# A change to a kernel

A Trainium2 kernel in Tile for eight cores. Each change is traced through the code before it is run; then its result is given, and at the end why.

## The inputs

From the reference program:

~~~python
D_MODEL = 1024
BATCH = 1
SEQ = 1024
DEPTH = 1
GRID_W = 64
MEM_LEN = 256
BRANCH_W = D_MODEL // 2
N_BRANCH = 3
DN_HEADS = 4
DN_HEAD_DIM = BRANCH_W // DN_HEADS
DN_CHUNK = 64
CONV_W = 5
CONV_PAD = CONV_W // 2
ATT_HEADS = 8
ATT_KV_HEADS = 2
ATT_GROUP = ATT_HEADS // ATT_KV_HEADS
ATT_HEAD_DIM = BRANCH_W // ATT_HEADS
ROPE_AXIS_DIM = ATT_HEAD_DIM // 2
ROPE_PAIRS = ROPE_AXIS_DIM // 2
ROPE_THETA = 10000.0
Q_BLOCK = 128
X_HEADS = 4
X_HEAD_DIM = BRANCH_W // X_HEADS
D_FF = 4 * D_MODEL
EPS = 1e-6
DN_QKV_COLS = 3 * BRANCH_W
DN_Z_COLS = BRANCH_W
DN_BETA_COLS = 2 * DN_HEADS
DN_ALPHA_COLS = 2 * DN_HEADS
ATT_Q_COLS = ATT_HEADS * ATT_HEAD_DIM
ATT_KV_COLS = ATT_KV_HEADS * ATT_HEAD_DIM
X_Q_COLS = X_HEADS * X_HEAD_DIM
GATE_COLS = N_BRANCH * D_MODEL
IN_SPLITS = (DN_QKV_COLS, DN_Z_COLS, DN_BETA_COLS, DN_ALPHA_COLS, ATT_Q_COLS, ATT_KV_COLS, ATT_KV_COLS, X_Q_COLS, GATE_COLS)
IN_COLS = sum(IN_SPLITS)
~~~

## The kernel

This version passes the check below.

~~~python
import numpy as np
import ml_dtypes
import concourse.bass as bass
from concourse import mybir
from concourse.libnrt import PhysicalAddress, get_dma_mask_from_physical, logical_to_physical_core_id
F32 = mybir.dt.float32
BF = mybir.dt.bfloat16
ACT = mybir.ActivationFunctionType
ALU = mybir.AluOpType
AX = mybir.AxisListType
GROUPS = [list(range(8))]
EPS = 1e-6
def input_shard_spec():
    return {}
def _tables():
    bf = ml_dtypes.bfloat16
    p = np.arange(128)
    eye = np.eye(128, dtype=np.float32)
    rev = eye[::-1].copy()
    le = (p[:, None] <= p[None, :]).astype(np.float32)
    gt = (p[:, None] > p[None, :]).astype(np.float32)
    ones = np.ones((128, 128), np.float32)
    neg = np.where(p[None, :] < p[:, None], -30000.0, 0.0).astype(np.float32)
    masks = []
    b = 1
    while b < 128:
        m = (((p[:, None] // b) % 2 == 1) & (p[None, :] // b == p[:, None] // b - 1)).astype(np.float32)
        masks.append(m)
        b *= 2
    cb = np.concatenate([eye, rev, ones, le, gt, np.tile(neg, (1, 4))] + masks, axis=1).astype(bf)
    cf = np.concatenate([le, gt, ones, eye], axis=1).astype(np.float32)
    inv = 10000.0 ** (-np.arange(16, dtype=np.float64) / 16)
    rope = np.zeros((2, 128, 2, 8, 64), np.float32)
    for d in range(2):
        t = np.arange(1024) if d == 0 else 1023 - np.arange(1024)
        ang = np.stack([(t // 64)[:, None] * inv, (t % 64)[:, None] * inv], 1)
        c, s = np.cos(ang), np.sin(ang)
        cc = np.stack([c, c], 2).reshape(1024, 64)
        ss = np.stack([s, -s], 2).reshape(1024, 64)
        rope[d, :, 0] = cc.reshape(8, 128, 64).transpose(1, 0, 2)
        rope[d, :, 1] = ss.reshape(8, 128, 64).transpose(1, 0, 2)
    perm = np.stack([eye, rev]).astype(bf)
    z = np.zeros_like(eye)
    xsel = np.stack([np.concatenate([eye, z], 1), np.concatenate([z, rev], 1)]).astype(bf)
    flag = np.array([[0.0], [1.0]], np.float32)
    return cb, cf, rope.reshape(2, 128, 1024), perm, xsel, flag
def blk(j):
    return slice(j * 128, (j + 1) * 128)
def flat(ap):
    return ap.rearrange("p a b -> p (a b)")
def tri(ap, a):
    return ap.rearrange("p (a b) -> p a b", a=a)
def kernel(tc, ins, outs):
    nc = tc.nc
    out = outs[0]
    x, mem, w_in = ins["x"], ins["mem"], ins["w_in"]
    cb_d, cf_d, rope_d, perm_d, xsel_d, flag_d = [nc.inline_tensor(t, name=n) for t, n in zip(_tables(), ["tcb", "tcf", "trope", "tperm", "txsel", "tflag"])]
    pid = nc.partition_id()
    dr = pid % 2
    hd = pid // 2
    left, right = "left", "right"
    def pool(name, side, **kw):
        with tc.using_default_side(side):
            cm = tc.sbuf_pool(name=name, **kw)
            return cm, cm.__enter__()
    cst_cm, cst = pool("cst", left, bufs=1)
    wst_cm, wst = pool("wst", left, bufs=5)
    p1w_cm, p1w = pool("p1w", right, bufs=1)
    wA, wB, wC = [p1w.tile([128, 4, 1024], BF, tag=t, bufs=1, name=t) for t in ("wA", "wB", "wC")]
    p1b_cm, p1b = pool("p1b", right, bufs=1)
    p1a_cm, p1a = pool("p1a", left, bufs=1)
    ps_cm = tc.psum_pool(name="ps", bufs=1)
    ps = ps_cm.__enter__()
    def PM(nm, dt=F32):
        return ps.tile([128, 512 if dt == F32 else 1024], dt, tag="mm", bufs=4, name=nm)
    def PF(nm, dt=F32):
        return ps.tile([128, 512 if dt == F32 else 1024], dt, tag="fl", bufs=4, name=nm)
    mm = nc.tensor.matmul
    tp = nc.tensor.transpose
    tt = nc.vector.tensor_tensor
    stt = nc.vector.scalar_tensor_tensor
    ts = nc.vector.tensor_scalar
    act = nc.scalar.activation
    gtt = nc.gpsimd.tensor_tensor
    def row8(ap):
        return ap.unsqueeze(1).to_broadcast([128, 8, 128])
    def col(ap, n=8, m=128):
        return ap.unsqueeze(2).to_broadcast([128, n, m])
    one1 = cst.tile([1, 2], F32, name="one1")
    nc.vector.memset(one1[:], 1.0)
    act(one1[:, 1:2], one1[:, 0:1], ACT.Sqrt)
    perm = cst.tile([128, 128], BF, name="perm")
    nc.sync.dma_start(out=perm[:], in_=perm_d[bass.ds(dr, 1), :, :].rearrange("o p f -> p (o f)"))
    cb = cst.tile([128, 2048], BF, name="cb")
    ident, revI, ones_b = cb[:, 0:128], cb[:, 128:256], cb[:, 256:384]
    ULb, UGb = cb[:, 384:512], cb[:, 512:640]
    neg4 = cb[:, 640:1152]
    def lmask(l):
        return cb[:, 1152 + 128 * l:1280 + 128 * l]
    qr = p1a.tile([128, 16, 64], BF, name="qr")
    dgr = p1a.tile([128, 2, 5, 128], BF, tag="f4", bufs=5, name="dgr")
    ksq = p1a.tile([128, 2, 512], BF, tag="sq", bufs=2, name="ksq")
    wqkv = [p1a.tile([128, 8, 128], BF, name="wqkv%d" % i) for i in range(3)]
    pc = p1a.tile([128, 3, 516], BF, name="pc")
    diag = p1a.tile([128, 3, 5, 128], BF, name="diag")
    xT = p1a.tile([128, 8, 1024], BF, name="xT")
    R = p1a.tile([128, 514], F32, name="R")
    wxq = p1a.tile([128, 8, 128], BF, name="wxq")
    rows = p1a.tile([39, 128], BF, name="rows")
    for i, nm in enumerate(("mix_norm_w", "mem_norm_w", "ffn_norm_w")):
        nc.scalar.dma_start(out=rows[8 * i:8 * i + 8, :], in_=ins[nm][0, :].rearrange("(k p) -> k p", p=128))
    for i in range(3):
        nc.gpsimd.dma_start(out=rows[24 + 5 * i:29 + 5 * i, :], in_=ins["dn_conv_w"][0, :, bass.ds(hd * 128 + 512 * i, 128)])
    scb = cst.tile([128, 2], BF, name="scb")
    scal = cst.tile([128, 4], F32, name="scal")
    nc.scalar.dma_start(out=scb[:, 0:1], in_=ins["dn_a_log"][0, bass.ds(dr, 1), bass.ds(hd, 1)].to_broadcast([128, 1]))
    nc.scalar.dma_start(out=scb[:, 1:2], in_=ins["dn_dt_bias"][0, bass.ds(dr, 1), bass.ds(hd, 1)].to_broadcast([128, 1]))
    nc.scalar.dma_start(out=scal[:, 0:1], in_=flag_d[bass.ds(dr, 1), :].to_broadcast([128, 1]))
    qkw = cst.tile([128, 2, 64], F32, name="qkw")
    nc.gpsimd.dma_start(out=qkw[:, 0], in_=ins["q_norm_w"][0:1, :].to_broadcast([128, 64]))
    nc.gpsimd.dma_start(out=qkw[:, 1], in_=ins["k_norm_w"][0:1, :].to_broadcast([128, 64]))
    def wcols(c0, n):
        return w_in[0, :, bass.ds(c0, n)].rearrange("(k p) c -> p k c", p=128)
    xts = []
    xbig = [wst.tile([128, 4, 1024], BF, tag="w", name="xt") for _ in range(2)]
    for j in range(8):
        t = xbig[j // 4][:, j % 4]
        nc.sync.dma_start(out=t, in_=x[0, bass.ds((j + dr * (7 - 2 * j)) * 128, 128), :])
        xts.append(t)
        if j == 1:
            nc.sync.dma_start(out=cb[:, 0:384], in_=cb_d[:, 0:384])
        if j == 4:
            nc.sync.dma_start(out=wqkv[1][:], in_=wcols(hd * 128 + 512, 128))
    watt = p1a.tile([128, 8, 194], BF, name="watt")
    nc.sync.dma_start(out=watt[:, :, 0:64], in_=wcols(pid * 64 + 2064, 64))
    nc.sync.dma_start(out=watt[:, :, 64:128], in_=wcols((pid // 4) * 64 + 2576, 64))
    nc.sync.dma_start(out=watt[:, :, 128:192], in_=wcols((pid // 4) * 64 + 2704, 64))
    nc.sync.dma_start(out=watt[:, :, 192:193], in_=wcols(dr * 4 + hd + 2048, 1), allow_slow_non_contiguous=True)
    nc.sync.dma_start(out=watt[:, :, 193:194], in_=wcols(dr * 4 + hd + 2056, 1), allow_slow_non_contiguous=True)
    cf = cst.tile([128, 512], F32, name="cf")
    nc.sync.dma_start(out=cf[:], in_=cf_d[:, :])
    U_le, U_gt, ones_f, ident_f = [cf[:, blk(i)] for i in range(4)]
    nc.sync.dma_start(out=cb[:, 384:2048], in_=cb_d[:, 384:2048])
    rope = p1a.tile([128, 2, 8, 64], F32, name="rope")
    xown = cst.tile([128, 1024], BF, name="xown")
    nc.sync.dma_start(out=xown[:], in_=x[0, bass.ds(pid * 128, 128), :])
    mts = [p1b.tile([128, 1024], BF, tag="memt", bufs=2, name="memt") for _ in range(2)]
    wkv = p1b.tile([128, 8, 256], BF, name="wkv")
    xsel = cst.tile([128, 256], BF, name="xsel")
    dnw = cst.tile([128, 128], BF, name="dnw")
    fnw = cst.tile([128, 1024], BF, name="fnw")
    def late_loads(tok):
        def ld(dst, src, c):
            nc.gpsimd.tensor_copy(c, tok)
            nc.sync.dma_start(out=dst, in_=src)
        ld(rope[:].rearrange("p a b c -> p (a b c)"), rope_d[bass.ds(dr, 1), :, :].rearrange("o p f -> p (o f)"), rope[0:1, 0, 0, 0:1])
        ld(wqkv[0][:], wcols(hd * 128, 128), wqkv[0][0:1, 0, 0:1])
        ld(wqkv[2][:], wcols(hd * 128 + 1024, 128), wqkv[2][0:1, 0, 0:1])
        ld(wxq[:], wcols(hd * 128 + 2832, 128), wxq[0:1, 0, 0:1])
        for j in range(2):
            ld(mts[j][:], mem[0, j * 128:(j + 1) * 128, :], mts[j][0:1, 0:1])
        for a in range(2):
            ld(wkv[:, :, blk(a)], ins["w_mem_kv"][0, :, bass.ds(hd * 128 + 512 * a, 128)].rearrange("(k p) c -> p k c", p=128), wkv[0:1, 0, 128 * a:128 * a + 1])
        ld(xsel[:], xsel_d[bass.ds(pid // 4, 1), :, :].rearrange("o p f -> p (o f)"), xsel[0:1, 0:1])
        ld(dnw[:], ins["dn_norm_w"][0:1, :].to_broadcast([128, 128]), dnw[0:1, 0:1])
        ld(fnw[:], ins["final_norm_w"][:].unsqueeze(0).to_broadcast([128, 1024]), fnw[0:1, 0:1])
    gch = {}
    gorder = (1, 2, 3, 0, 4, 5, 6)
    def load_gate(after=None):
        c = gorder[len(gch)]
        t = wst.tile([128, 8, 512], BF, tag="w", bufs=5, name="wg")
        c0 = 1536 if c == 0 else 3344 + 512 * (c - 1)
        if after is not None:
            gw = nc.gpsimd.tensor_copy(t[0:1, 0, 0:1], after)
        nc.sync.dma_start(out=t[:], in_=w_in[0, :, c0:c0 + 512].rearrange("(k p) c -> p k c", p=128))
        gch[c] = t
        return gw if after is not None else None
    wbr, wo = {}, []
    def load_br(n, pl, bufs):
        t = pl.tile([128, 4, 1024], BF, tag="w", bufs=bufs, name="wb")
        src = ins["w_branch"][0, n]
        nc.sync.dma_start(out=t[:], in_=src.rearrange("(k p) c -> p k c", p=128))
        wbr[n] = t
    wup, wdn = [], []
    def load_up(pl, bufs, tag="w"):
        c = len(wup)
        t = pl.tile([128, 8, 512], BF, tag=tag, bufs=bufs, name="wup")
        return wup.append(t), t, ins["w_up"][0, :, c * 512:(c + 1) * 512].rearrange("(k p) c -> p k c", p=128)
    def load_dn(pl, bufs, tag="w"):
        c = len(wdn)
        t = pl.tile([128, 4, 1024], BF, tag=tag, bufs=bufs, name="wdn")
        return wdn.append(t), t, ins["w_down"][0, c * 512:(c + 1) * 512, :].rearrange("(k p) c -> p k c", p=128)
    def load(f, pl, bufs, after=None, tag="w"):
        _, t, src = f(pl, bufs, tag)
        if after is not None:
            nc.gpsimd.tensor_copy(t[0:1, 0, 0:1], after)
        nc.sync.dma_start(out=t[:], in_=src)
    Ya = cst.tile([128, 8, 192], BF, name="Ya")
    Yo = cst.tile([128, 8, 128], BF, name="Yo")
    Ra = cst.tile([128, 8, 192], BF, name="Ra")
    Ro = cst.tile([128, 8, 128], BF, name="Ro")
    gT = cst.tile([128, 3, 8, 128], BF, name="gT")
    zs = cst.tile([128, 4, 128], BF, name="zs")
    xoT = cst.tile([128, 8, 128], BF, name="xoT")
    wvec = cst.tile([128, 39], F32, name="wvec")
    wmix, wmem, wffn = wvec[:, 0:8], wvec[:, 8:16], wvec[:, 16:24]
    nhalf = cst.tile([128, 16], F32, name="nhalf")
    nc.gpsimd.memset(nhalf[:], -0.5)
    epsc = cst.tile([128, 1], F32, name="epsc")
    nc.gpsimd.memset(epsc[:], EPS)
    nc.gpsimd.memset(pc[:, :, 0:2], 0.0)
    def rsq(o, i, n, scale):
        nc.gpsimd.tensor_scalar(o, i, scale, EPS, ALU.mult, ALU.add)
        gtt(o, o, nhalf[:, 0:n], ALU.pow)
    sm = cst.tile([128, 12, 8], F32, name="sm")
    sp, g, nal, bet, bk2, kbs, vbs = [sm[:, i] for i in range(7)]
    nc.vector.tensor_copy(scal[:, 1:3], scb[:])
    ss = cst.tile([128, 16], F32, name="ss")
    rs = cst.tile([128, 16], F32, name="rs")
    def sumsq(t, c, on_act):
        jk = p1a.tile([128, 1024], BF, tag="junk", bufs=1, name="junk")
        if on_act:
            act(jk[:], t, ACT.Square, accum_out=ss[:, c:c + 1])
        else:
            nc.vector.tensor_tensor_reduce(jk[:], t, t, 1.0, 0.0, ALU.mult, ALU.add, ss[:, c:c + 1])
    def xpose(h):
        for d2 in range(4):
            pt = PM("ptx", BF)
            for dd in range(2):
                d = d2 * 2 + dd
                for j in range(4):
                    tp(pt[:, dd * 512 + j * 128:dd * 512 + j * 128 + 128], xts[4 * h + j][:, blk(d)], perm[:])
            if h == 0 and d2 == 0:
                pw = PF("prow", BF)
                tp(pw[:, 0:39], rows[:], ident[0:39, 0:39])
                nc.vector.tensor_copy(wvec[:], pw[:, 0:39])
            for dd in range(2):
                d = d2 * 2 + dd
                o = xT[:, d, h * 512:(h + 1) * 512]
                i = pt[:, dd * 512:dd * 512 + 512]
                if dd and d2 in (1, 3):
                    act(o, i, ACT.Copy, scale=wmix[:, d:d + 1])
                else:
                    ts(o, i, wmix[:, d:d + 1], None, ALU.mult)
    for j in range(4):
        sumsq(xts[j], j, j % 2 == 0)
    sumsq(xts[4], 4, True)
    act(rs[:, 0:5], ss[:, 0:5], ACT.Sqrt, scale=1.0 / 1024, bias=epsc[:])
    nc.vector.reciprocal(rs[:, 0:5], rs[:, 0:5])
    xpose(0)
    rhi = cst.tile([128, 2, 8], BF, name="rhi")
    nc.vector.tensor_copy(rhi[:, 0, 0:5], rs[:, 0:5])
    tt(rhi[:, 1, 0:5], rs[:, 0:5], rhi[:, 0, 0:5], ALU.subtract)
    for e in range(2):
        tt(dgr[:, e], perm[:].unsqueeze(1).to_broadcast([128, 5, 128]), col(rhi[:, e, 0:5], 5), ALU.mult)
    xh = p1a.tile([128, 8, 2], BF, name="xh")
    ph = PF("pxh")
    for d in range(8):
        mm(ph[:, 2 * d:2 * d + 2], xts[4][:, blk(d)], perm[:, 0:2], start=True, stop=True)
    tt(xh[:], tri(ph[:, 0:16], 8), col(wmix, 8, 2), ALU.mult)
    wCf = flat(wC[:])
    cv, kR, kS, qvS = tri(wCf[:, 0:1536], 3), wCf[:, 1536:2048], wCf[:, 2048:2560], tri(wCf[:, 2560:3584], 2)
    qvR = tri(wB[:, 3], 2)
    qT, kT, vT = (cv[:, 0], qvR[:, 0]), (cv[:, 1], kR), (cv[:, 2], qvR[:, 1])
    def bk(t, j):
        return t[j // 4][:, blk(j % 4)]
    def pair_send(dst, src, nm):
        with tc.collective(replica_groups=GROUPS, shared_outs=[dst], sems=1, stream=nm) as cc:
            (recv,) = cc.sems
            for arm in tc.SwitchCoreId([mybir.EngineType.Pool], n=128):
                rank = arm.logical % 8
                peer = logical_to_physical_core_id(arm.logical - rank + (rank ^ 1), arm.node_id_4, trn_type="TRN2")
                to = PhysicalAddress.from_phys(peer)
                mask = get_dma_mask_from_physical(int(arm) % 128, peer)
                cc.remote_dma(dst, src, remote_sem=recv, pid=to.pnc, routing_id=to.rid, dma_engine_mask=mask)
            cc.wait_inc(recv, 16, acquire=[dst])
    def qkv_proj(i, ph=None):
        pp = PM("ppq") if i == 1 else PF("ppq")
        for k in range(8):
            mm(pp[:], wqkv[i][:, k], xT[:, k, 0:512], start=k == 0, stop=k == 7)
        ph = PF("pph") if ph is None else ph
        for k in range(8):
            mm(ph[:, 0:2], wqkv[i][:, k], xh[:, k], start=k == 0, stop=k == 7)
        return pp, ph
    def qkv_fin(i, t):
        pp, ph = t
        tt(pc[:, i, 2:514], pp[:], R[:, 0:512], ALU.mult)
        tt(pc[:, i, 514:516], ph[:, 0:2], R[:, 512:514], ALU.mult)
    def conv(i, snd):
        pp = PM("ppc") if i == 1 else PF("ppc")
        for t in range(5):
            ci = mm(pp[:], diag[:, i, t], pc[:, i, t:t + 512], start=t == 0, stop=t == 4)
        if i == 1:
            act(snd[:, ::-1], pp[:], ACT.Silu)
            return ci, act(cv[:, i], pp[:], ACT.Silu)
        with tc.issue_after(tti.ins):
            act(snd[:, ::-1], pp[:], ACT.Silu)
            act(cv[:, i], pp[:], ACT.Silu)
    kp = qkv_proj(1)
    xpose(1)
    weff = cst.tile([128, 3, 5], F32, name="weff")
    wdf = cst.tile([128, 3, 5], F32, name="wdf")
    cw3 = tri(wvec[:, 24:39], 3)
    tt(wdf[:], cw3[:, :, ::-1], cw3, ALU.subtract)
    stt(flat(weff[:]), flat(wdf[:]), scal[:, 0:1], wvec[:, 24:39], ALU.mult, ALU.add)
    for i in (1, 0, 2):
        for t in range(5):
            nc.gpsimd.tensor_scalar(diag[:, i, t], ident, weff[:, i, t:t + 1], 1.0, ALU.mult, ALU.mult)
    pp = PF("prr")
    for e in range(2):
        mm(pp[:, 0:512], ones_b, flat(dgr[:, e, 0:4]), start=e == 0, stop=e == 1)
    nc.vector.tensor_copy(R[:, 0:512], pp[:, 0:512])
    pp = PF("prr")
    for e in range(2):
        mm(pp[:, 0:2], ones_b, dgr[:, e, 4, 0:2], start=e == 0, stop=e == 1)
    nc.vector.tensor_copy(R[:, 512:514], pp[:, 0:2])
    qkv_fin(1, kp)
    ki, ka = conv(1, kS)
    with tc.issue_after(ka.ins):
        nali = act(nal[:, 0:1], scal[:, 1:2], ACT.Exp)
    with tc.issue_after(nali.ins):
        spd = act(one1[:, 1:2], one1[:, 0:1], ACT.Softplus)
    pair_send(kR, kS, "k")
    for j in range(5, 8):
        sumsq(xts[j], j, True)
    rsq(rs[:, 5:8], ss[:, 5:8], 3, 1.0 / 1024)
    sumsq(xown[:], 8, False)
    late_loads(kR[0:1, 0:1])
    rsq(rs[:, 8:9], ss[:, 8:9], 1, 1.0 / 1024)
    for _ in range(2):
        load_gate(kR[0:1, 0:1])
    permf = p1a.tile([128, 128], F32, name="permf")
    nc.vector.tensor_copy(permf[:], perm[:])
    pp = PF("prl")
    with tc.issue_after(ki.ins):
        mm(pp[:, 0:8], permf[:], rs[:, 0:8], start=True, stop=True)
    rsl = cst.tile([128, 8], F32, name="rsl")
    nc.vector.tensor_copy(rsl[:], pp[:, 0:8])
    pa = p1a.tile([128, 8, 192], F32, name="pa")
    ab = cst.tile([128, 8, 2], F32, name="ab")
    pas = []
    def pa_copy(j2):
        for jj in range(2):
          with tc.issue_after(spd.ins):
            j = j2 * 2 + jj
            act(pa[:, j, :], pas[j2][:, jj * 256:jj * 256 + 192], ACT.Copy, scale=rsl[:, j:j + 1])
    for j2 in range(4):
        pp = PM("ppa")
        for jj in range(2):
            j = j2 * 2 + jj
            for k in range(8):
                mm(pp[:, jj * 256:jj * 256 + 194], xT[:, k, blk(j)], watt[:, k, :], start=k == 0, stop=k == 7)
        tt(ab[:, 2 * j2:2 * j2 + 2], tri(pp[:], 2)[:, :, 192:194], col(rsl[:, 2 * j2:2 * j2 + 2], 2, 2), ALU.mult)
        pas.append(pp)
        if j2 < 3:
            pa_copy(j2)
        else:
            tt(pa[:, 6:8], tri(pp[:], 2)[:, :, 0:192], col(rsl[:, 6:8], 2, 192), ALU.mult)
    pls, pns = [], []
    for h in range(2):
        tt(ksq[:, h], kT[h], kT[h], ALU.mult)
        if h == 0:
            pn2 = PF("pn")
        pn = pn2[:, 4 * h:4 * h + 4]
        for j in range(4):
            mm(pn[:, j:j + 1], ksq[:, h, blk(j)], ones_b[:, 0:1], start=True, stop=True)
        pl = PM("plt")
        for j in range(4):
            pli = mm(pl[:, blk(j)], kT[h][:, blk(j)], kT[h][:, blk(j)], start=True, stop=True)
        pls.append(pl)
        pns.append(pn)
    with tc.issue_after(pli.ins):
        qps = [qkv_proj(0, pn2[:, 16:18])]
    spi = act(sp, ab[:, :, 1], ACT.Softplus, bias=scal[:, 2:3])
    ts(g, sp, nal[:, 0:1], -1.0, ALU.mult, ALU.mult)
    gU = p1a.tile([128, 2, 8, 128], BF, tag="f4", bufs=5, name="gU")
    ghi = cst.tile([128, 2, 8], BF, name="ghi")
    nc.vector.tensor_copy(ghi[:, 0], g)
    tt(ghi[:, 1], g, ghi[:, 0], ALU.subtract)
    for h in range(2):
        for e in range(2):
            gi = tt(gU[:, e, 4 * h:4 * h + 4], ULb.unsqueeze(1).to_broadcast([128, 4, 128]), col(ghi[:, e, 4 * h:4 * h + 4], 4), ALU.mult)
    pg = PF("pg")
    mm(pg[:, 0:8], U_le, g, start=True, stop=True)
    mm(pg[:, 8:16], U_gt, g, start=True, stop=True)
    mm(pg[:, 16:24], ones_f, g, start=True, stop=True)
    DT = tri(wA[:, 0], 8)
    D = p1a.tile([128, 8, 128], BF, name="D")
    eg = cst.tile([128, 24], F32, name="eg")
    act(eg[:], pg[:, 0:24], ACT.Exp)
    act(bet, ab[:, :, 0], ACT.Tanh, scale=0.5)
    ts(bet, bet, 0.5, 0.5, ALU.mult, ALU.add)
    for h in range(2):
        pp = PM("pD")
        for j in range(4):
            for e in range(2):
                mm(pp[:, blk(j)], gU[:, e, 4 * h + j], UGb, start=e == 0, stop=False)
            pdi = mm(pp[:, blk(j)], neg4[:, 0:128], ident, start=False, stop=True)
        dex = act(flat(D[:, 4 * h:4 * h + 4]), pp[:], ACT.Exp)
    xo = p1a.tile([128, 1024], BF, tag="junk", bufs=1, name="xo")
    hTo = cst.tile([128, 8, 128], BF, tag="acc", bufs=1, name="hTo")
    ts(xo[:], xown[:], rs[:, 8:9], None, ALU.mult)
    pto = PF("pto", BF)
    for d in range(8):
        tp(pto[:, blk(d)], xo[:, blk(d)], ident)
    for h in range(2):
        pp = PF("pdt")
        for e in range(2):
            mm(pp[:], UGb, flat(gU[:, e, 4 * h:4 * h + 4]), start=e == 0, stop=False)
        pdl = mm(pp[:], ident, neg4, start=False, stop=True)
        act(flat(DT[:, 4 * h:4 * h + 4]), pp[:], ACT.Exp)
    nn = cst.tile([128, 16], F32, name="nn")
    kth = cst.tile([128, 16], F32, name="kth")
    kq = cst.tile([128, 8], F32, name="kq")
    GD = p1a.tile([128, 8, 128], BF, name="GD")
    L = tri(wA[:, 1], 8)
    LTm = [p1a.tile([128, 8, 128], BF, tag="sq", bufs=2, name="Lm0")]
    T, TT = tri(wA[:, 2], 8), tri(wA[:, 3], 8)
    for h in range(2):
        sl = slice(4 * h, 4 * h + 4)
        pn, pl = pns[h], pls[h]
        tt(flat(GD[:, sl]), pl[:], flat(D[:, sl]), ALU.mult)
        ts(nn[:, sl], pn[:, 0:4], EPS, None, ALU.add)
        nc.vector.reciprocal(kq[:, sl], nn[:, sl])
        tt(bk2[:, sl], bet[:, sl], kq[:, sl], ALU.mult)
        tt(kbs[:, sl], bk2[:, sl], eg[:, sl], ALU.mult)
        li = tt(L[:, sl], GD[:, sl], col(bk2[:, sl], 4), ALU.mult)
        tt(LTm[0][:, sl], L[:, sl], lmask(0).unsqueeze(1).to_broadcast([128, 4, 128]), ALU.mult)
        tt(T[:, sl], ident.unsqueeze(1).to_broadcast([128, 4, 128]), LTm[0][:, sl], ALU.subtract)
        pt = PM("ptt", BF)
        for j in range(4):
            tp(pt[:, blk(j)], T[:, 4 * h + j], ident)
        tti = nc.scalar.copy(flat(TT[:, sl]), pt[:, 0:512])
    xqT = p1b.tile([128, 512], BF, name="xqT")
    pxq = PF("pxq")
    with tc.issue_after(pdl.ins):
        for k in range(8):
            mm(pxq[:], wxq[:, k], xT[:, k, 0:512], start=k == 0, stop=k == 7)
    with tc.issue_after(li.ins):
        qkv_fin(0, qps[0])
    gtt(kth[:, 0:8], nn[:, 0:8], nhalf[:, 0:8], ALU.pow)
    gtt(vbs, bet, kth[:, 0:8], ALU.mult)
    gtt(wkv[:], wkv[:], col(wmem, 8, 256), ALU.mult)
    f4 = lambda nm: p1a.tile([128, 8, 2, 64], F32, tag="f4", bufs=5, name=nm)
    cwc, cws, qks, qn = f4("cwc"), f4("cws"), f4("qks"), f4("qn")
    for a, c in enumerate((cwc, cws)):
        for b in range(2):
            gtt(c[:, :, b], rope[:, a], qkw[:, b].unsqueeze(1).to_broadcast([128, 8, 64]), ALU.mult)
    qk = pa[:, :, 0:128].rearrange("p a (b c) -> p a b c", b=2)
    act(qks[:], qk, ACT.Square)
    ssq = cst.tile([128, 16], F32, name="ssq")
    vaug = p1b.tile([128, 8, 65], BF, name="vaug")
    nc.gpsimd.tensor_copy(vaug[:, :, 0:64], pa[:, :, 128:192])
    nc.gpsimd.memset(vaug[:, :, 64:65], 1.0)
    nP2 = [tri(wB[:, i], 8) for i in range(3)]
    def halves(t, h, b):
        v = flat(t[:, 4 * h:4 * h + 4]).rearrange("p (m t b) -> p t m b", t=2, b=b)
        return v[:, 0], v[:, 1]
    def pview(ap, b):
        return ap.rearrange("p (m b) -> p m b", b=b)
    def zero_half(l):
        for h in range(2):
            nc.gpsimd.memset(halves(nP2[l % 3], h, 1 << l)[0], 0.0)
    for l in range(1, 4):
        zero_half(l)
    for l in range(1, 5):
        m = p1b.tile([128, 8, 128], BF, tag="ltm", bufs=6, name="LTm")
        for h in range(2):
            mi = tt(m[:, 4 * h:4 * h + 4], L[:, 4 * h:4 * h + 4], lmask(l).unsqueeze(1).to_broadcast([128, 4, 128]), ALU.mult)
        LTm.append(m)
        if l == 1:
            with tc.issue_after(mi.ins):
                tt(xqT[:], pxq[:], R[:, 0:512], ALU.mult)
            with tc.issue_after(mi.ins):
                tt(hTo[:], tri(pto[:], 8), col(wmix), ALU.mult)
            with tc.issue_after(mi.ins):
                nc.vector.tensor_reduce(ssq[:], qks[:].rearrange("p a b c -> p (a b) c"), AX.X, ALU.add)
            rsq(ssq[:], ssq[:], 16, 1.0 / 64)
    lvs, nps = {}, {}
    def odd(ap, b, w):
        return ap.rearrange("p (m t b) -> p t m b", t=2, b=b)[:, w]
    def own_units():
        for c in gorder:
            pp = PF("pgt")
            if c == 0:
                for k in range(8):
                    mm(pp[:], hTo[:, k], gch[c][:, k], start=k == 0, stop=k == 7)
                zt = cst.tile([128, 512], BF, tag="zt", bufs=1, name="zt")
                act(zt[:], pp[:], ACT.Tanh, scale=0.5)
                ts(zt[:], zt[:], 1.0, 0.5, ALU.add, ALU.mult)
                tt(zt[:], pp[:], zt[:], ALU.mult)
                gtt(zs[:], tri(zt[:], 4), dnw[:].unsqueeze(1).to_broadcast([128, 4, 128]), ALU.mult)
                yield
            else:
                for n in range(4):
                    for k in range(8):
                        mm(pp[:, blk(n)], gch[c][:, k, blk(n)], hTo[:, k], start=k == 0, stop=k == 7)
                    if n == 1:
                        yield
                act(flat(gT[:, (c - 1) // 2, ((c - 1) % 2) * 4:((c - 1) % 2) * 4 + 4]), pp[:], ACT.Tanh, scale=0.5)
                yield
        pt = PF("pto2", BF)
        for d in range(8):
            tp(pt[:, blk(d)], xown[:, blk(d)], ident)
        nc.scalar.copy(flat(xoT[:]), pt[:])
        yield
    gens = {"own": own_units()}
    def fill(*names):
        for n in names:
            next(gens[n], None)
    def drain(n):
        for _ in gens[n]:
            pass
    for l in range(1, 7):
        if l == 2:
            qkv_fin(2, qkv_proj(2))
            conv(0, qvS[:, 0])
            conv(2, qvS[:, 1])
            pair_send(qvR, qvS, "qv")
            gwi = load_gate(qvR[0:1, 0, 0:1])
            for _ in range(4):
                load_gate()
            load_br(0, wst, 5)
            for l2 in (5, 6):
                m = p1b.tile([128, 8, 128], BF, tag="ltm", bufs=6, name="LTm")
                with tc.issue_after(gwi.ins):
                    for h in range(2):
                        gtt(m[:, 4 * h:4 * h + 4], L[:, 4 * h:4 * h + 4], lmask(l2).unsqueeze(1).to_broadcast([128, 4, 128]), ALU.mult)
                LTm.append(m)
        elif l != 6:
            fill("own")
        b = 1 << l
        nP = nP2[l % 3]
        for h in range(2):
            pp = PM("pinv")
            for j in range(4):
                mm(pp[:, j * 64:j * 64 + 64], LTm[l][:, 4 * h + j], odd(TT[:, 4 * h + j], b, 1), start=True, stop=True)
            npi = nps[l] = nc.scalar.mul(halves(nP, h, b)[1], pview(pp[:, 0:256], b), -1.0)
        for h in range(2):
            if l < 6:
                p3 = PM("pinv3")
                for j in range(4):
                    mm(p3[:, j * 64:j * 64 + 64], T[:, 4 * h + j], odd(nP[:, 4 * h + j], b, 1), start=True, stop=True)
                e = halves(TT, h, b)[1]
                p4 = PM("pinv2")
                for j in range(4):
                    mm(p4[:, j * 64:j * 64 + 64], nP[:, 4 * h + j], odd(T[:, 4 * h + j], b, 0), start=True, stop=True)
                tt(e, pview(p3[:, 0:256], b), e, ALU.add)
                e = halves(T, h, b)[0]
                lv = lvs[l] = tt(e, pview(p4[:, 0:256], b), e, ALU.add)
            else:
                p3 = PM("pinv3")
                for j in range(4):
                    mm(p3[:, j * 64:j * 64 + 64], T[:, 4 * h + j], odd(nP[:, 4 * h + j], b, 1), start=True, stop=True)
                e = halves(TT, h, b)[1]
                lve = tt(e, pview(p3[:, 0:256], b), e, ALU.add)
        if l < 4:
            zero_half(l + 3)
    for b in range(2):
        with tc.issue_after(lvs[2].ins):
            tt(qn[:, :, b], pa[:, :, b * 64:b * 64 + 64], tri(ssq[:], 8)[:, :, b].unsqueeze(2).to_broadcast([128, 8, 64]), ALU.mult)
    mg4 = "p a b c -> p (a b c)"
    gtt(qks[:].rearrange(mg4), qn[:].rearrange(mg4), cwc[:].rearrange(mg4), ALU.mult)
    qn2 = f4("qn2")
    with tc.issue_after(lvs[3].ins):
        tt(qn2[:].rearrange(mg4), qn[:].rearrange(mg4), cws[:].rearrange(mg4), ALU.mult)
    hx = "p a b (x h c) -> p (a b x) h c"
    o5 = qr[:].rearrange("p a (x h c) -> p (a x) h c", x=2, h=2)
    t5 = qks[:].rearrange(hx, x=2, h=2)
    s5 = qn2[:].rearrange(hx, x=2, h=2)
    if True:
        for hh in range(2):
            gtt(o5[:, :, hh], t5[:, :, hh], s5[:, :, 1 - hh], ALU.add)
    qsq = p1a.tile([128, 1024], BF, tag="sq", bufs=2, name="qsq")
    with tc.issue_after(lv.ins):
      for h in range(2):
        tt(qsq[:, h * 512:(h + 1) * 512], qT[h], qT[h], ALU.mult)
    pq = PF("pnq")
    for j in range(8):
        mm(pq[:, j:j + 1], qsq[:, blk(j)], ones_b[:, 0:1], start=True, stop=True)
    with tc.issue_after(nps[1].ins):
        for j in range(2):
            sumsq(mts[j][:], 9 + j, True)
    rsq(rs[:, 9:11], ss[:, 9:11], 2, 1.0 / 1024)
    aqT = p1b.tile([65, 1024], BF, name="aqT")
    akT = p1b.tile([65, 1024], BF, name="akT")
    nc.gpsimd.memset(akT[64:65, :], 1.0)
    ptk0, ptv0 = PM("ptk", BF), PM("ptv", BF)
    for j in range(4):
        tp(ptk0[:, blk(j)], kT[0][:, blk(j)], ident)
    for j in range(4):
        pki = tp(ptv0[:, blk(j)], vT[0][:, blk(j)], ident)
    for b, dst in ((0, aqT), (1, akT)):
        pt = PF("pta", BF)
        for j in range(8):
            with tc.issue_after(pki.ins):
                tp(pt[0:64, blk(j)], qr[:, 2 * j + b], ident)
        nc.scalar.copy(dst[0:64, :], pt[0:64, :])
    p1a_cm.__exit__(None, None, None)
    wup_cm, wupp = pool("wup", left, bufs=3, reuse_waits="tile")
    load_br(2, wupp, 3)
    for c in range(2):
        t = wupp.tile([128, 4, 1024], BF, tag="w", bufs=3, name="wo")
        nc.sync.dma_start(out=t[:], in_=ins["w_out"][0, c * 512:(c + 1) * 512, :].rearrange("(k p) c -> p k c", p=128))
        wo.append(t)
    load_br(1, wst, 5)
    p1d_cm, p1d = pool("p1d", right, bufs=1, reuse_waits="tile")
    p1c_cm, p1c = pool("p1c", right, bufs=1, reuse_waits="tile")
    def T2(nm, dt=BF, shape=(128, 8, 128)):
        return p1c.tile(list(shape), dt, tag="b2", bufs=2, name=nm)
    def T4(nm, dt=BF, shape=(128, 8, 256)):
        return p1c.tile(list(shape), dt, tag="b4", bufs=5, name=nm)
    ATK, vk, qI = T4("ATK"), T4("vk"), T4("qI")
    mT = p1d.tile([128, 8, 256], BF, name="mT")
    dgm = p1d.tile([128, 2, 128], F32, name="dgm")
    Rm = p1d.tile([128, 256], F32, name="Rm")
    mkT = p1d.tile([128, 256], BF, name="mkT")
    mv = p1d.tile([128, 2, 129], BF, name="mv")
    xm = cst.tile([128, 4], F32, name="xm")
    dxm = p1d.tile([128, 4, 128], BF, name="dxm")
    pxT = p1d.tile([128, 2, 512], BF, name="pxT")
    dv = nc.vector.partition_id() % 2
    def mem_units():
        for j in range(2):
            nc.gpsimd.tensor_scalar(dgm[:, j], ident_f, rs[:, 9 + j:10 + j], 1.0, ALU.mult, ALU.mult)
        nc.gpsimd.memset(mv[:, :, 128:129], 1.0)
        for j in range(2):
            pt = PF("ptm", BF)
            for d in range(8):
                tp(pt[:, blk(d)], mts[j][:, blk(d)], ident)
            nc.scalar.copy(mT[:, :, blk(j)], tri(pt[:], 8))
            yield
        pp = PF("prm")
        mm(pp[:, 0:256], ones_f, flat(dgm[:]), start=True, stop=True)
        nc.scalar.copy(Rm[:], pp[:, 0:256])
        yield
        pp = PF("pmk")
        for k in range(8):
            mm(pp[:, 0:256], wkv[:, k, 0:128], mT[:, k], start=k == 0, stop=k == 7)
        tt(mkT[:], pp[:, 0:256], Rm[:], ALU.mult)
        yield
        pp = PF("pmv")
        for j in range(2):
            for k in range(8):
                mm(pp[:, blk(j)], mT[:, k, blk(j)], wkv[:, k, 128:256], start=k == 0, stop=k == 7)
        for j in range(2):
            act(mv[:, j, 0:128], pp[:, blk(j)], ACT.Copy, scale=rs[:, 9 + j:10 + j])
        yield
        for q in range(2):
            pp = PF("pxs")
            for j in range(2):
                mm(pp[:, j * 256:j * 256 + 256], xqT[:, blk(2 * q + j)], mkT[:], start=True, stop=True)
            nc.vector.tensor_reduce(xm[:, 2 * q:2 * q + 2], tri(pp[:], 2), AX.X, ALU.max)
        for j in range(4):
            nc.gpsimd.tensor_scalar(dxm[:, j], ident, xm[:, j:j + 1], -1.0, ALU.mult, ALU.mult)
        nc.gpsimd.memset(Ya[:, :, 64:192], 0.0)
        yield
        yield
        for m in range(2):
            pp = PF("pxt")
            mm(pp[:], mkT[:, blk(m)], xqT[:], start=True, stop=False)
            mm(pp[:], ones_b, flat(dxm[:]), start=False, stop=True)
            act(pxT[:, m], pp[:], ACT.Exp, scale=128.0 ** -0.5)
        yield
        yield
        for q in range(2):
            po = PF("pxo")
            for j in range(2):
                for m in range(2):
                    mm(po[:, j * 256:j * 256 + 129], pxT[:, m, blk(2 * q + j)], mv[:, m], start=m == 0, stop=m == 1)
            rec = cst.tile([128, 4], F32, tag="rec", bufs=2, name="rec")
            nc.vector.reciprocal(rec[:, 0:2], tri(po[:], 2)[:, :, 128])
            for j in range(2):
                jj = 2 * q + j
                ts(Ya[:, bass.ds(dv * (7 - 2 * jj) + jj, 1), 64:192], po[:, j * 256:j * 256 + 128].unsqueeze(1), rec[:, j:j + 1], None, ALU.mult)
        yield
    mx = cst.tile([128, 8], F32, name="mx")
    mx2 = cst.tile([128, 8, 2], F32, name="mx2")
    dmx = p1d.tile([128, 8, 128], BF, name="dmx")
    def att_units():
        def maxes(j):
            for h2 in range(2):
                pp = PF("psm") if j < 4 else PM("psm")
                mm(pp[:], aqT[0:64, blk(j)], akT[0:64, h2 * 512:(h2 + 1) * 512], start=True, stop=True)
                nc.vector.tensor_reduce(mx2[:, j, h2:h2 + 1], pp[:], AX.X, ALU.max)
            tt(mx[:, j:j + 1], mx2[:, j, 0:1], mx2[:, j, 1:2], ALU.max)
            nc.gpsimd.tensor_scalar(dmx[:, j], ident, mx[:, j:j + 1], -1.0, ALU.mult, ALU.mult)
        for j in range(4):
            maxes(j)
            yield
        pTs = ([], [])
        def maxrow(h):
            pp = PM("pmr")
            mm(pp[64:65, :], ones_b[:, 0:1], flat(dmx[:, 4 * h:4 * h + 4]), start=True, stop=True)
            nc.scalar.copy(aqT[64:65, h * 512:(h + 1) * 512], pp[64:65, :])
        def probs(h, k2):
            pT = p1b.tile([128, 2, 512], BF, tag="ltm", bufs=6, name="pT")
            for kk in range(2):
                pp = PM("pst")
                mm(pp[:], akT[:, blk(2 * k2 + kk)], aqT[:, h * 512:(h + 1) * 512], start=True, stop=True)
                act(pT[:, kk], pp[:], ACT.Exp, scale=0.125)
            pTs[h].append(pT)
        def values(h):
            po = PM("pov")
            for j in range(4):
                for k in range(8):
                    mm(po[:, j * 128:j * 128 + 65], pTs[h][k // 2][:, k % 2, blk(j)], vaug[:, k], start=k == 0, stop=k == 7)
            rec = cst.tile([128, 4], F32, tag="rec", bufs=2, name="rec")
            nc.vector.reciprocal(rec[:], tri(po[:], 4)[:, :, 64])
            for j in range(4):
                jj = 4 * h + j
                ts(Ya[:, bass.ds(dv * (7 - 2 * jj) + jj, 1), 0:64], po[:, j * 128:j * 128 + 64].unsqueeze(1), rec[:, j:j + 1], None, ALU.mult)
        maxrow(0)
        for k2 in range(4):
            maxes(4 + k2)
            probs(0, k2)
            yield
        maxrow(1)
        for k2 in range(2):
            probs(1, k2)
            yield
        values(0)
        yield
        for k2 in range(2, 4):
            probs(1, k2)
            yield
        values(1)
        yield
    gens.update(mem=mem_units(), att=att_units())
    egd = T2("egd")
    for h in range(2):
        pt = PM("ptk", BF) if h else ptk0
        for j in range(4 * h):
            tp(pt[:, blk(j)], kT[h][:, blk(j)], ident)
        sl = slice(4 * h, 4 * h + 4)
        tt(vk[:, sl, 128:256], tri(pt[:, 0:512], 4), col(kbs[:, sl], 4), ALU.mult)
        for j in range(4):
            act(ATK[:, 4 * h + j, 128:256], pt[:, blk(j)], ACT.Copy, scale=eg[:, 8 + 4 * h + j:9 + 4 * h + j])
        pt = PM("ptv", BF) if h else ptv0
        for j in range(4 * h):
            tp(pt[:, blk(j)], vT[h][:, blk(j)], ident)
        if h:
            tt(vk[:, sl, 0:128], tri(pt[:, 0:512], 4), col(vbs[:, sl], 4), ALU.mult)
        else:
            for j in range(4):
                act(vk[:, j, 0:128], pt[:, blk(j)], ACT.Copy, scale=vbs[:, j:j + 1])
        pp = PM("pat")
        for j in range(4):
            mm(pp[:, blk(j)], kT[h][:, blk(j)], qT[h][:, blk(j)], start=True, stop=True)
        tt(ATK[:, sl, 0:128], tri(pp[:], 4), DT[:, sl], ALU.mult)
        tt(egd[:, sl], ident.unsqueeze(1).to_broadcast([128, 4, 128]), col(eg[:, sl], 4), ALU.mult)
        pp = PM("pre")
        mm(pp[:], ones_b, flat(egd[:, sl]), start=True, stop=True)
        tt(qI[:, sl, 0:128], tri(pp[:], 4), tri(qT[h], 4), ALU.mult)
        gtt(qI[:, sl, 128:256], ident.unsqueeze(1).to_broadcast([128, 4, 128]), col(eg[:, 16 + 4 * h:20 + 4 * h], 4), ALU.mult)
    ts(nn[:, 8:16], pq[:, 0:8], EPS, 128.0, ALU.add, ALU.mult)
    gtt(kth[:, 8:16], nn[:, 8:16], nhalf[:, 8:16], ALU.pow)
    uw, QM = T4("uw"), T4("QM")
    S = T2("S")
    def do_uw(j2):
        pp = PM("puw")
        for jj in range(2):
            j = 2 * j2 + jj
            mm(pp[:, jj * 256:jj * 256 + 256], TT[:, j], vk[:, j], start=True, stop=True)
        nc.scalar.copy(flat(uw[:, 2 * j2:2 * j2 + 2]), pp[:])
    def do_qm(j2):
        pp = PM("pqm")
        for jj in range(2):
            j = 2 * j2 + jj
            mm(pp[:, jj * 256:jj * 256 + 256], uw[:, j, 128:256], ATK[:, j], start=True, stop=True)
        tt(flat(QM[:, 2 * j2:2 * j2 + 2]), flat(qI[:, 2 * j2:2 * j2 + 2]), pp[:], ALU.subtract)
    def scan(j):
        if j < 7:
            pp = PM("psc")
            mm(pp[:, 0:128], ATK[:, j, 128:256], uw[:, j, 0:128], start=True, stop=j == 0)
            if j:
                mm(pp[:, 0:128], QM[:, j, 128:256], S[:, j], start=False, stop=True)
            nc.scalar.copy(S[:, j + 1], pp[:, 0:128])
        po = PM("po")
        mm(po[:, 0:128], ATK[:, j, 0:128], uw[:, j, 0:128], start=True, stop=j == 0)
        if j:
            mm(po[:, 0:128], QM[:, j, 0:128], S[:, j], start=False, stop=True)
        ts(Yo[:, bass.ds(dv * (7 - 2 * j) + j, 1), :], po[:, 0:128].unsqueeze(1), kth[:, 8 + j:9 + j], None, ALU.mult)
    do_uw(0)
    do_uw(1)
    do_qm(0)
    do_uw(2)
    scan(0)
    do_qm(1)
    scan(1)
    do_uw(3)
    scan(2)
    do_qm(2)
    scan(3)
    do_qm(3)
    for j in range(4, 8):
        scan(j)
    with tc.collective(replica_groups=GROUPS, shared_outs=[Ro[:]], sems=1, stream="o") as cc:
        (recv,) = cc.sems
        inc = cc.remote_dma_broadcast_einops(Ro[:], Yo[:], remote_sem=recv, rearrange="R p S f -> S p R f")
        cc.wait_inc(recv, inc, acquire=[Ro[:]])
    for t in ("wA", "wB", "wC"):
        load(load_up, p1w, 1, Yo[0:1, 0, 0:1], tag=t)
    p1c_cm.__exit__(None, None, None)
    wu2_cm, wu2 = pool("wu2", left, bufs=1, reuse_waits="tile")
    sq0 = cst.tile([128, 1], F32, name="sq0")
    for _ in range(3):
        load(load_up, wu2, 3, Yo[0:1, 0, 0:1])
    for _ in range(4):
        fill("own", "att")
    for _ in range(4):
        fill("att", "mem")
    for _ in range(3):
        fill("att", "mem", "own")
    pdn = PF("pdn")
    mm(pdn[:], ident, Ro[:, 0:8:2, :], start=True, stop=False)
    mm(pdn[:], revI, Ro[:, 1:8:2, :], start=False, stop=True)
    osq = p1d.tile([128, 128], F32, name="osq")
    so = cst.tile([128, 8], F32, name="so")
    for h in range(4):
        act(osq[:], pdn[:, blk(h)], ACT.Square, accum_out=so[:, h:h + 1])
    yz = p1d.tile([128, 4, 128], F32, name="yz")
    tt(flat(yz[:]), pdn[:], flat(zs[:]), ALU.mult)
    rsq(so[:, 4:8], so[:, 0:4], 4, 1.0 / 128)
    yd = p1d.tile([128, 4, 128], BF, name="yd")
    tt(yd[:], yz[:], col(so[:, 4:8], 4), ALU.mult)
    for _ in range(5):
        fill("att", "mem", "own")
    drain("mem")
    drain("att")
    with tc.collective(replica_groups=GROUPS, shared_outs=[Ra[:]], sems=1, stream="a") as cc:
        (recv,) = cc.sems
        inc = cc.remote_dma_broadcast_einops(Ra[:], Ya[:], remote_sem=recv, rearrange="R p S f -> S p R f")
        cc.wait_inc(recv, inc, acquire=[Ra[:]])
    drain("own")
    pt = PM("ptd", BF)
    for h in range(4):
        tp(pt[:, blk(h)], yd[:, h], ident)
    ydT = cst.tile([128, 4, 128], BF, tag="zt", bufs=1, name="ydT")
    nc.scalar.copy(flat(ydT[:]), pt[:, 0:512])
    acc = cst.tile([128, 1024], F32, tag="acc", bufs=1, name="acc")
    def branch(n, yT, last=None):
        for h in range(2):
            pp = PM("pbr")
            for d in range(4):
                for k in range(4):
                    mm(pp[:, blk(d)], wbr[n][:, k, blk(4 * h + d)], yT[:, k], start=k == 0, stop=k == 3)
            last(h, flat(gT[:, n, 4 * h:4 * h + 4]), pp)
    def first(h, gt, pp):
        stt(acc[:, h * 512:(h + 1) * 512], gt, 1.0, pp[:], ALU.add, ALU.mult)
    branch(0, ydT, first)
    p1d_cm.__exit__(None, None, None)
    p1b_cm.__exit__(None, None, None)
    p2_cm, p2 = pool("p2", right, bufs=1, reuse_waits="tile")
    pp = PM("pyt")
    for m in range(4):
        for e in range(2):
            mm(pp[64 * e:64 * e + 64, blk(m)], Ra[:, 2 * m + e, 0:64], revI if e else ident, start=True, stop=True)
    yaT = p2.tile([128, 4, 128], BF, name="yaT")
    nc.scalar.copy(flat(yaT[:]), pp[:])
    yw = yaT[0:1, 0, 0:1]
    for _ in range(2):
        load(load_up, wst, 5, yw)
    load(load_dn, wst, 5, yw)
    load(load_dn, p2, 1, yw)
    for n in range(2):
        load(load_dn, wst, 5)
    for n in range(3):
        load(load_dn, wupp, 3)
    load(load_dn, p1w, 1, tag="wA")
    pp = PM("pyx")
    for h in range(4):
        mm(pp[:, blk(h)], Ra[:, 2 * h, 64:192], xsel[:, 0:128], start=True, stop=False)
        mm(pp[:, blk(h)], Ra[:, 2 * h + 1, 64:192], xsel[:, 128:256], start=False, stop=True)
    yxT = p2.tile([128, 4, 128], BF, name="yxT")
    nc.vector.tensor_copy(flat(yxT[:]), pp[:])
    mgT = p2.tile([128, 8, 128], BF, name="mgT")
    def tmp():
        return p2.tile([128, 512], F32, tag="tmp", bufs=3, name="tmp")
    def second(h, gt, pp):
        cs = slice(h * 512, (h + 1) * 512)
        t = tmp()
        stt(t[:], gt, 1.0, pp[:], ALU.add, ALU.mult)
        tt(acc[:, cs], t[:], acc[:, cs], ALU.add)
    def third(h, gt, pp):
        t = tmp()
        stt(t[:], gt, 1.0, pp[:], ALU.add, ALU.mult)
        tt(flat(mgT[:, 4 * h:4 * h + 4]), t[:], acc[:, h * 512:(h + 1) * 512], ALU.add)
    branch(1, yaT, second)
    branch(2, yxT, third)
    x2T = p2.tile([128, 8, 128], F32, name="x2T")
    hfT = p2.tile([128, 8, 128], BF, name="hfT")
    x2h = p2.tile([128, 8, 128], BF, name="x2h")
    x2l = p2.tile([128, 8, 128], BF, name="x2l")
    x2s = p2.tile([128, 8, 128], BF, name="x2s")
    for h in range(2):
        sl = slice(4 * h, 4 * h + 4)
        po = PM("pwo")
        for d in range(4):
            for k in range(8):
                mm(po[:, blk(d)], wo[k // 4][:, k % 4, blk(4 * h + d)], mgT[:, k], start=k == 0, stop=k == 7)
        stt(flat(x2T[:, sl]), po[:], 0.5, flat(xoT[:, sl]), ALU.mult, ALU.add)
        for d in range(4 * h, 4 * h + 4):
            act(hfT[:, d], x2T[:, d], ACT.Copy, scale=wffn[:, d:d + 1])
        act(flat(x2s[:, sl]), flat(x2T[:, sl]), ACT.Square)
        nc.scalar.copy(flat(x2h[:, sl]), flat(x2T[:, sl]))
        gtt(x2l[:, sl], x2T[:, sl], x2h[:, sl], ALU.subtract)
    hid = p2.tile([128, 32, 128], BF, name="hid")
    x2 = p2.tile([128, 1024], F32, name="x2")
    s2 = p2.tile([128, 10], F32, name="s2")
    for c in range(8):
        pp = PM("pup")
        for n in range(4):
            for k in range(8):
                mm(pp[:, blk(n)], wup[c][:, k, blk(n)], hfT[:, k], start=k == 0, stop=k == 7)
        rl = p2.tile([128, 512], F32, tag="tmp", bufs=3, name="rl")
        act(rl[:], pp[:], ACT.Relu)
        tt(flat(hid[:, 4 * c:4 * c + 4]), rl[:], rl[:], ALU.mult)
        if c in (3, 4):
            h = c - 3
            pr = PF("pres")
            for d in range(4):
                mm(pr[:, blk(d)], x2h[:, 4 * h + d], ident, start=True, stop=False)
                mm(pr[:, blk(d)], x2l[:, 4 * h + d], ident, start=False, stop=True)
            nc.vector.tensor_copy(x2[:, h * 512:(h + 1) * 512], pr[:])
        if c == 5:
            pr = PF("pss")
            for d in range(8):
                mm(pr[:, 0:1], x2s[:, d], ones_b[:, 0:1], start=d == 0, stop=d == 7)
            ts(s2[:, 1:2], pr[:, 0:1], 1.0 / 1024, EPS, ALU.mult, ALU.add)
            nc.vector.reciprocal(s2[:, 2:3], s2[:, 1:2])
            act(sq0[:], s2[:, 1:2], ACT.Sqrt)
    cuts = [(0, 448), (448, 768), (768, 896), (896, 1024)]
    x3 = p2.tile([128, 1024], F32, name="x3")
    yo = p2.tile([128, 1024], BF, name="yo")
    j3 = p2.tile([128, 512], BF, name="j3")
    evr = p2.tile([128, 8, 1], F32, name="evr")
    r3 = p2.tile([128, 2], F32, name="r3")
    parts = []
    for n, (a, b) in enumerate(cuts):
        pd = PM("pdown")
        for kk in range(32):
            mm(pd[:, 0:b - a], hid[:, kk], wdn[kk // 4][:, kk % 4, a:b], start=kk == 0, stop=kk == 31)
        stt(x3[:, a:b], pd[:, 0:b - a], s2[:, 2:3], x2[:, a:b], ALU.mult, ALU.add)
        if n < 3:
            act(j3[:, 0:b - a], x3[:, a:b], ACT.Square, accum_out=s2[:, 4 + n:5 + n])
        else:
            nc.vector.tensor_tensor_reduce(j3[:, 0:b - a], x3[:, a:b], x3[:, a:b], 1.0, 0.0, ALU.mult, ALU.add, s2[:, 7:8])
            act(r3[:, 0:1], s2[:, 7:8], ACT.Sqrt, scale=1.0 / 1024, bias=s2[:, 9:10])
            nc.vector.reciprocal(r3[:, 1:2], r3[:, 0:1])
        tt(yo[:, a:b], x3[:, a:b], fnw[:, a:b], ALU.mult)
        if n == 2:
            nc.vector.tensor_reduce(s2[:, 8:9], s2[:, 4:7], AX.X, ALU.add)
            ts(s2[:, 9:10], s2[:, 8:9], 1.0 / 1024, EPS, ALU.mult, ALU.add)
        if n < 3:
            e = wu2.tile([128, 8, b - a], BF, tag="w", bufs=3, name="ev%d" % n)
        else:
            e = p1w.tile([128, 8, b - a], BF, tag="wB", bufs=1, name="ev3")
        parts.append(e)
        with tc.collective(replica_groups=GROUPS, shared_outs=[e[:]], sems=1, stream="f%d" % n) as cc:
            (recv,) = cc.sems
            inc = cc.remote_dma_broadcast_einops(e[:], yo[:, a:b], remote_sem=recv, repeat="R p f -> S p R f")
            cc.wait_inc(recv, inc, acquire=[e[:]])
    with tc.collective(replica_groups=GROUPS, shared_outs=[evr[:]], sems=1, stream="fr") as cc:
        (recv,) = cc.sems
        inc = cc.remote_dma_broadcast_einops(evr[:], r3[:, 1:2], remote_sem=recv, repeat="R p f -> S p R f")
        cc.wait_inc(recv, inc, acquire=[evr[:]])
    of = out[0].rearrange("(r p) f -> p r f", p=128)
    fin = [wst.tile([128, 4, 1024], BF, tag="w", name="fin") for _ in range(2)]
    for r in range(8):
        for n, (a, b) in enumerate(cuts):
            o = fin[r // 4][:, r % 4, a:b]
            if r in (2, 4, 7) or (r == 0 and n in (1, 2)):
                act(o, parts[n][:, r], ACT.Copy, scale=evr[:, r, 0:1])
            else:
                ts(o, parts[n][:, r], evr[:, r, 0:1], None, ALU.mult)
        nc.sync.dma_start(out=of[:, r:r + 1, :], in_=fin[r // 4][:, r % 4:r % 4 + 1])
    p2_cm.__exit__(None, None, None)
    p1w_cm.__exit__(None, None, None)
    wu2_cm.__exit__(None, None, None)
    wup_cm.__exit__(None, None, None)
    ps_cm.__exit__(None, None, None)
    wst_cm.__exit__(None, None, None)
    cst_cm.__exit__(None, None, None)
~~~

## The check

Each version is built for the chip and then run in the instruction-level simulator with its race detector on. The run must end, and the outputs must be finite and agree with the reference within bounds. A version can fail by a data race, a semaphore race, a deadlock, NaN or inf, wrong values, a read of memory that it has not written, or a refusal by the build. The simulator fills memory that was never written with NaN and refuses most reads of bytes that still belong to an earlier tile. Tile gives a tile its slot at its first write; tiles of one tag take their slots in the order in which the code first writes them, while other ready work may be reordered; a deadlock over slots is found when the kernel is built.

## Change 1, to the kernel above

~~~diff
--- before.py
+++ after.py
@@ -463,19 +463,12 @@
             nc.gpsimd.memset(halves(nP2[l % 3], h, 1 << l)[0], 0.0)
     for l in range(1, 4):
         zero_half(l)
-    for l in range(1, 5):
+    def mask(l, eng):
         m = p1b.tile([128, 8, 128], BF, tag="ltm", bufs=6, name="LTm")
         for h in range(2):
-            mi = tt(m[:, 4 * h:4 * h + 4], L[:, 4 * h:4 * h + 4], lmask(l).unsqueeze(1).to_broadcast([128, 4, 128]), ALU.mult)
+            eng(m[:, 4 * h:4 * h + 4], L[:, 4 * h:4 * h + 4], lmask(l).unsqueeze(1).to_broadcast([128, 4, 128]), ALU.mult)
         LTm.append(m)
-        if l == 1:
-            with tc.issue_after(mi.ins):
-                tt(xqT[:], pxq[:], R[:, 0:512], ALU.mult)
-            with tc.issue_after(mi.ins):
-                tt(hTo[:], tri(pto[:], 8), col(wmix), ALU.mult)
-            with tc.issue_after(mi.ins):
-                nc.vector.tensor_reduce(ssq[:], qks[:].rearrange("p a b c -> p (a b) c"), AX.X, ALU.add)
-            rsq(ssq[:], ssq[:], 16, 1.0 / 64)
+    mask(1, tt)
     lvs, nps = {}, {}
     def odd(ap, b, w):
         return ap.rearrange("p (m t b) -> p t m b", t=2, b=b)[:, w]
@@ -513,6 +506,14 @@
             pass
     for l in range(1, 7):
         if l == 2:
+            with tc.issue_after(lvs[1].ins):
+                mask(2, tt)
+                tt(xqT[:], pxq[:], R[:, 0:512], ALU.mult)
+                tt(hTo[:], tri(pto[:], 8), col(wmix), ALU.mult)
+                mask(3, tt)
+                nc.vector.tensor_reduce(ssq[:], qks[:].rearrange("p a b c -> p (a b) c"), AX.X, ALU.add)
+                mask(4, tt)
+            rsq(ssq[:], ssq[:], 16, 1.0 / 64)
             qkv_fin(2, qkv_proj(2))
             conv(0, qvS[:, 0])
             conv(2, qvS[:, 1])
@@ -521,13 +522,10 @@
             for _ in range(4):
                 load_gate()
             load_br(0, wst, 5)
-            for l2 in (5, 6):
-                m = p1b.tile([128, 8, 128], BF, tag="ltm", bufs=6, name="LTm")
-                with tc.issue_after(gwi.ins):
-                    for h in range(2):
-                        gtt(m[:, 4 * h:4 * h + 4], L[:, 4 * h:4 * h + 4], lmask(l2).unsqueeze(1).to_broadcast([128, 4, 128]), ALU.mult)
-                LTm.append(m)
-        elif l != 6:
+            with tc.issue_after(gwi.ins):
+                mask(5, gtt)
+                mask(6, gtt)
+        elif l > 2:
             fill("own")
         b = 1 << l
         nP = nP2[l % 3]
@@ -590,12 +588,13 @@
         tp(ptk0[:, blk(j)], kT[0][:, blk(j)], ident)
     for j in range(4):
         pki = tp(ptv0[:, blk(j)], vT[0][:, blk(j)], ident)
+    ptas = []
     for b, dst in ((0, aqT), (1, akT)):
         pt = PF("pta", BF)
         for j in range(8):
             with tc.issue_after(pki.ins):
                 tp(pt[0:64, blk(j)], qr[:, 2 * j + b], ident)
-        nc.scalar.copy(dst[0:64, :], pt[0:64, :])
+        ptas.append((dst, pt))
     p1a_cm.__exit__(None, None, None)
     wup_cm, wupp = pool("wup", left, bufs=3, reuse_waits="tile")
     load_br(2, wupp, 3)
@@ -743,7 +742,10 @@
             tt(vk[:, sl, 0:128], tri(pt[:, 0:512], 4), col(vbs[:, sl], 4), ALU.mult)
         else:
             for j in range(4):
-                act(vk[:, j, 0:128], pt[:, blk(j)], ACT.Copy, scale=vbs[:, j:j + 1])
+                vki = act(vk[:, j, 0:128], pt[:, blk(j)], ACT.Copy, scale=vbs[:, j:j + 1])
+            with tc.issue_after(vki.ins):
+                for dst, pta in ptas:
+                    nc.scalar.copy(dst[0:64, :], pta[0:64, :])
         pp = PM("pat")
         for j in range(4):
             mm(pp[:, blk(j)], kT[h][:, blk(j)], qT[h][:, blk(j)], start=True, stop=True)
@@ -751,9 +753,10 @@
         tt(egd[:, sl], ident.unsqueeze(1).to_broadcast([128, 4, 128]), col(eg[:, sl], 4), ALU.mult)
         pp = PM("pre")
         mm(pp[:], ones_b, flat(egd[:, sl]), start=True, stop=True)
-        tt(qI[:, sl, 0:128], tri(pp[:], 4), tri(qT[h], 4), ALU.mult)
+        qi = tt(qI[:, sl, 0:128], tri(pp[:], 4), tri(qT[h], 4), ALU.mult)
         gtt(qI[:, sl, 128:256], ident.unsqueeze(1).to_broadcast([128, 4, 128]), col(eg[:, 16 + 4 * h:20 + 4 * h], 4), ALU.mult)
-    ts(nn[:, 8:16], pq[:, 0:8], EPS, 128.0, ALU.add, ALU.mult)
+    with tc.issue_after(qi.ins):
+        ts(nn[:, 8:16], pq[:, 0:8], EPS, 128.0, ALU.add, ALU.mult)
     gtt(kth[:, 8:16], nn[:, 8:16], nhalf[:, 8:16], ALU.pow)
     uw, QM = T4("uw"), T4("QM")
     S = T2("S")
~~~

### Trace

1. Hunks in order.
   - Hunk 1: the loop over masks 1 to 4 becomes `mask(l, eng)`, with only `mask(1, tt)` called there. The evacuations of `pxq` and `pto` and the reduction into `ssq` leave that place (tags "ltm", "fl").
   - Hunk 2: masks 2 to 4 and the three moved Vector operations enter `if l == 2`, after `lvs[1]`; `rsq(ssq...)` follows.
   - Hunk 3: masks 5 and 6 go through `mask(…, gtt)`, and `elif l != 6` becomes `elif l > 2`, so `fill("own")` runs at l = 3, 4, 5, 6.
   - Hunks 4 and 5: the `pta` copies move into the h = 0 trip, after `vki`.
   - Hunk 6: the `nn[:, 8:16]` operation, reader of `pq`, is placed after `qi`.

2. Names first. `lvs[1]` is bound by `lv = lvs[l] = tt(e, ...)` in trip l = 1, under `if l < 6`, and the dictionary precedes the loop. `vki` is bound in the `else` arm, which runs only at h = 0, and the copies stand inside that arm, once. `mi` has no reader left. The `mask` inside `pair_send` is a local name. `gwi` is set by a `load_gate` with an `after` argument, so it is an instruction. All names resolve.

3. Does each mask exist before its reader? `LTm` has entry 0 from the h loop and entry 1 from `mask(1, tt)`, which trip 1 reads. Trip 2 appends 2, 3, 4, then 5 and 6, before `LTm[l]` is read at l = 2. Trips 3 and 6 read indices 3 and 6 of a seven-entry list. Tag "ltm" has six slots for masks 1 to 6, so none waits; `pT` comes later and takes slots of masks already consumed. `L` is never overwritten in the loop, so a late mask sees the same values.

4. Are the new operands legal? Masks 5 and 6 use the same Pool operands as before, all in SBUF. The moved `xqT` and `hTo` operations each read one PSUM tensor and one SBUF tensor on Vector, within the one-PSUM-input limit of the Trainium skill's "PSUM — Partial Sum Buffer". The `pta` copies remain on Scalar, which may read PSUM. `issue_after` adds edges only on the engine of its instruction: Vector for `lvs[1]` and `qi`, Scalar for `vki`, Pool for `gwi`; every operation in those blocks is on that engine. Legal.

5. Can holding `pto` and `pxq` to l = 2 lock tag "fl" (four slots)? Order of first writes: `pn2`, `ppq` of q, `pg`, `pto`, two `pdt`, `pxq`. When `pdt` comes, `pg` is freed by `act(eg[:], ...)`; each `pdt` is freed by its Exp. After `pxq` the holders are `pn2`, `ppq`, `pto`, `pxq`: exactly four. The next writes are `ppq` and `pph` of `qkv_proj(2)`. They need `pn2` and `ppq`, freed by the `nn` reads and `qkv_fin(0, qps[0])`, none of which needs `lvs[1]`. The two `ppc` tiles of conv need `pto` and `pxq`, freed after `lvs[1]`; `lvs[1]` uses `pinv`, `pinv3` and `pinv2`, all tag "mm". No cycle.

6. Does the own generator read `hTo` too early? Its first `fill` was at l = 1, where `hTo` would now be unwritten. The condition `l > 2` starts it at l = 3, after the write in trip 2. Own fills in the loop are l = 3, 4, 5, 6, four in number. The old `elif l != 6` gave l = 1, 3, 4, 5, also four. Both leave chunks 1 and 2 finished, each needing two resumptions.

7. Slots at the end of the loop. The fourth resumption finishes chunk 2 with its Tanh, so no `pgt` is open afterwards. Then `pq`, `pta`, `pta` hold three slots. The next "fl" write is in `att_units` or the own generator, and the three are freed by the `pta` copies and the `nn` operation. Those depend on `vki` and `qi`, whose chain after the loop uses tag "mm" only. Even a further open `pgt` would make only four. Closed.

8. Does tag "mm" lock in the h loop? At h = 0 the holders are `ptk0`, `ptv0`, `pat`, `pre`: four. `ptk0` is freed by the `vk` product and the ATK copies, and `ptv0` by the four `vki` copies, before h = 1 takes its own. None of those waits for the `pta` copies, since the new edge runs from `vki` to them. `vk` lies in a pool that may reuse `p1a` space; the `p1a` reader near it is the transpose of `qr`, which needs a `pta` slot but not the copy. No circle through the space.

9. Readers of the moved results. `aqT` and `akT` are read first when `gens["att"]` is resumed, after the h loop; row 64 of `akT` is set by a separate memset. `xqT` is read by `mem_units`, later still. `ssq` is read by the `qn` operations after the loop, behind `rsq`. `qks` is squared into before trip 1 and overwritten by `gtt(qks...)` only after the loop, so the reduction at l = 2 sees squares, and Tile orders the later write behind it. `kth[:, 8:16]` is read by `scan`, after the `nn` line. Every value is the same as before.

10. Sync queue: slots of "wst". Two `xt` tiles and chunks 1, 2, 3 fill five. Chunks 0 and 4 take the `xt` slots, 5 waits for chunk 1, 6 for chunk 2, and `wb` 0 for chunk 3. With chunks 1 and 2 consumed in the loop, 5 and 6 still load, and chunk 3 is consumed in the later own fills, which need only loads ahead of `wb` 0. The last own count is 4 + 4 + 3 + 5 = 16 against 14 yields, so `zs` and `xoT` are written before their readers.

11. Weighing. The riskiest new access is the long hold of `pto` and `pxq` with all four "fl" slots taken; `qkv_fin(0, qps[0])`, free of `lvs[1]`, lets the next tiles in. The early `hTo` read is closed by `elif l > 2`. No ordering is lost, since Tile draws dependencies from the accesses. The forecast is that the version passes.

Verdict before the run: it passes the check (chance of passing: 88 in 100).

### Result

The version passed the check.

## Why change 1 passed

A near version read memory that it had not written, or went out of bounds:

~~~text
concourse.bass_interp.WorkerFailure: Worker process crashed during simulation: 1 (exit code 1), 2 (exit code 1), 3 (exit code 1), 5 (exit code 1), 6 (exit code 1), 7 (exit code 1), 8 (exit code 1)
Worker 1 raised RuntimeError: Attempt to read data for sbuf tensor hTo_723 (id: 76) accessed memory that's uninitialized
(The other workers' errors are in this exception's `raised`, and on stderr.)
~~~

From that version to this one:

~~~diff
--- before.py
+++ after.py
@@ -526,5 +526,5 @@
                 mask(5, gtt)
                 mask(6, gtt)
-        elif l != 6:
+        elif l > 2:
             fill("own")
         b = 1 << l
~~~

The easiest place to break was the read of `hTo`. The change takes `tt(hTo[:], tri(pto[:], 8), col(wmix), ALU.mult)` out of the code before the level loop and puts it inside `if l == 2`. The own generator reads `hTo` from its first resumption: with `gorder` starting at 1, `mm(pp[:, blk(n)], gch[c][:, k, blk(n)], hTo[:, k], ...)` runs for n = 0 and 1 before the first yield.

The line that keeps it right is `elif l > 2:`. It lets `fill("own")` run at l = 3, 4, 5 and 6, so each such matmul is written after the `hTo` write.

The near version differs only in `elif l != 6:`, which also fires at l = 1, one trip before the write. Its message says that a read of sbuf tensor `hTo_723` met uninitialized memory. It does not name the instruction; the reader is likely that chunk 1 matmul.

The rule comes from the code and the message: Tile orders a read behind writes already made, and a write placed later in the program cannot feed an earlier read. In the kernel before the change, the `hTo` write in the mask loop's `l == 1` trip, ahead of the level loop, protected the fill at l = 1.

On a chip. No chip run of this version is shown, and a pass in the simulator leaves that open.

The trace in hindsight. The forecast was right. Step 6 decided it: it saw that a fill at l = 1 would meet an unwritten `hTo`, and closed it with `l > 2`; the near version's run shows exactly that fault. Its counts hold: four fills either way, and 16 resumptions against 14 yields in step 10. Step 10's 16 does not cover `zs`, though: `yz` reads it after 4 + 4 + 3 = 11 resumptions, and it is written in time because the seventh resumption writes it.

Step 5 is false where it says "The two `ppc` tiles of conv need `pto` and `pxq`". `qkv_fin(2, qkv_proj(2))`, written before the convs, also empties two "fl" slots, and Tile allocates from free slots. The conclusion, no cycle, stands.

The pass settles the slot doubts of steps 5, 7, 8 and 10 for the build, and step 11 ranked that "fl" hold above the `hTo` read, which the near run shows to be the real edge.

To carry over. When a tile's only write moves into a later trip of an unrolled loop, find every generator resumption in earlier trips that reads the tile, and check that the condition guarding the resumption moved with the write.
